# A change to a kernel

A Trainium2 kernel in Tile for eight cores. Each change is traced through the code before it is run; then its result is given, and at the end why.

## The inputs

From the reference program:

~~~python
D_MODEL = 1024
BATCH = 1
SEQ = 1024
DEPTH = 1
CHUNK = 64
N_MEM = 256
EPS = 1e-6
ROPE_THETA = 10000.0
NEG = -1e30
A_HEADS = 4
A_DK = 64
A_DV = 2 * A_DK
A_QK_W = A_HEADS * 2 * A_DK
A_WIDTH = A_HEADS * A_DV
Q_BLOCK = 128
B_HEADS = 8
B_DH = 64
B_WIDTH = B_HEADS * B_DH
B_LEFT_CHUNKS = 8
B_MAX_REL = 256
X_HEADS = 4
X_DH = D_MODEL // X_HEADS
D_FF = -(-(8 * D_MODEL) // (3 * 256)) * 256
OFF_QA = 0
OFF_KA = OFF_QA + A_QK_W
OFF_VA = OFF_KA + A_QK_W
OFF_QB = OFF_VA + A_WIDTH
OFF_KB = OFF_QB + B_WIDTH
OFF_VB = OFF_KB + B_WIDTH
OFF_GA = OFF_VB + B_WIDTH
OFF_GB = OFF_GA + D_MODEL
IN_COLS = OFF_GB + D_MODEL
kernel_name = "hybrid_diffattn_chunkband_memxattn_swiglu"
_drawn_inputs = setup_float32
def setup_float32(seed: int = 0) -> dict:
    key = jax.random.key(0)
    ks = jax.random.split(key, 24)
    nrm = lambda k, shape, sc: jax.random.normal(k, shape, jnp.float32) * sc
    gain = lambda k, shape: 1.0 + 0.05 * jax.random.normal(k, shape, jnp.float32)
    L = DEPTH
    return {
        "x": nrm(ks[0], (BATCH, SEQ, D_MODEL), 1.0),
        "mem": nrm(ks[1], (BATCH, N_MEM, D_MODEL), 1.0),
        "norm_mix_g": gain(ks[2], (L, D_MODEL)),
        "w_in": nrm(ks[3], (L, D_MODEL, IN_COLS), D_MODEL ** -0.5),
        "lam_q1": nrm(ks[4], (L, A_DK), 0.1),
        "lam_k1": nrm(ks[5], (L, A_DK), 0.1),
        "lam_q2": nrm(ks[6], (L, A_DK), 0.1),
        "lam_k2": nrm(ks[7], (L, A_DK), 0.1),
        "subln_g": gain(ks[8], (L, A_DV)),
        "rel_bias": nrm(ks[9], (L, B_HEADS, 2 * B_MAX_REL + 1), 0.1),
        "w_up_a": nrm(ks[10], (L, A_WIDTH, D_MODEL), A_WIDTH ** -0.5),
        "w_up_b": nrm(ks[11], (L, B_WIDTH, D_MODEL), B_WIDTH ** -0.5),
        "w_out": nrm(ks[12], (L, D_MODEL, D_MODEL), D_MODEL ** -0.5),
        "norm_cross_g": gain(ks[13], (L, D_MODEL)),
        "norm_mem_g": gain(ks[14], (L, D_MODEL)),
        "w_cq": nrm(ks[15], (L, D_MODEL, D_MODEL), D_MODEL ** -0.5),
        "w_ckv": nrm(ks[16], (L, D_MODEL, 2 * D_MODEL), D_MODEL ** -0.5),
        "w_co": nrm(ks[17], (L, D_MODEL, D_MODEL), D_MODEL ** -0.5),
        "norm_ffn_g": gain(ks[18], (L, D_MODEL)),
        "w_gate_up": nrm(ks[19], (L, D_MODEL, 2 * D_FF), D_MODEL ** -0.5),
        "w_down": nrm(ks[20], (L, D_FF, D_MODEL), D_FF ** -0.5),
        "norm_final_g": gain(ks[21], (D_MODEL,)),
    }
def setup_float32(seed=0):
    import zlib
    import numpy as np
    out = dict(_drawn_inputs(seed))
    spreads = {}
    factors = {'lam_k1': 4.019,
     'lam_q2': 4.261,
     'rel_bias': 8.0,
     'norm_cross_g': 8.0,
     'norm_mem_g': 7.287,
     'norm_ffn_g': 8.0}
    for name, (base, spread) in spreads.items():
        noise = np.random.default_rng([zlib.crc32(name.encode()), seed]).standard_normal(out[name].shape)
        drawn = base * np.exp(spread * noise) if base else spread * noise
        out[name] = __import__('jax').numpy.asarray(drawn.astype(out[name].dtype))
    for name, factor in factors.items():
        out[name] = (out[name] * factor).astype(out[name].dtype)
    return out
def setup_inputs():
    return {k: jnp.asarray(v).astype(jnp.bfloat16) for k, v in setup_float32(0).items()}
~~~

## The kernel

This version passes the check below. Parts that the changes do not touch are left out, as marked.

~~~python
import numpy as np
import ml_dtypes
from concourse import mybir, bass
I32 = mybir.dt.int32
BF = mybir.dt.bfloat16
H = mybir.dt.float16
FR = mybir.dt.float32r
F32 = mybir.dt.float32
ACTF = mybir.ActivationFunctionType
ALU = mybir.AluOpType
AX = mybir.AxisListType
NEG = -1e30
EPS = 1e-6
LAM_INIT = 0.8 - 0.6
def input_shard_spec():
    return {"rel_bias": (None, ("core_a", "core_b", "hbm"), None)}
def _consts():
    eye = np.eye(128, dtype=np.float32)
    anti = eye[::-1].copy()
    mask = np.zeros((128, 128), np.float32)
    mask[:64, 64:] = NEG
    cm = np.concatenate([eye, anti, mask], axis=1).astype(ml_dtypes.bfloat16)
    inv = 1.0 / (10000.0 ** (np.arange(0, 64, 2, dtype=np.float32) / 64))
    ang = np.arange(1024, dtype=np.float32)[None, :] * inv[:, None]
    c, s = np.cos(ang), np.sin(ang)
    tab = np.stack([np.concatenate([c, c], 0), np.concatenate([s, -s], 0)], axis=1)
    return cm, np.ascontiguousarray(tab).astype(np.float16)
def kernel(tc, ins, outs):
    nc = tc.nc
    G8 = [list(range(8))]
    out = outs[0]
    x, mem, w_in = ins["x"], ins["mem"], ins["w_in"]
    cm_np, tab_np = _consts()
    cm_d = nc.inline_tensor(cm_np, name="cm_const")
    tab_d = nc.inline_tensor(tab_np, name="tab_const")
    def kp(w, n0=None, n1=None):
        a = w[0].rearrange("(k p) n -> p k n", p=128)
        return a if n0 is None else a[:, :, n0:n1]
    P = tc.tile_pool(name="P", bufs=1)
    pp = P.__enter__()
    PS = tc.tile_pool(name="PS", bufs=1, space=bass.MemoryType.PSUM)
    ps = PS.__enter__()
    def big():
        return ps.tile([128, 1024], F32, tag="big", bufs=2, name="big")
    def sm():
        return ps.tile([128, 512], F32, tag="sm", bufs=4, name="sm")
    def pst(dt):
        return ps.tile([128, 1024], dt, tag="sm", bufs=4, name="pst")
    def wtile(name, dt=BF):
        return pp.tile([128, 8, 1024], dt, tag="W", bufs=8, name=name)
    xall = wtile("xall")
    Win = wtile("Win")
    hT = wtile("hT")
    WinB, WinH = Win[:], Win[:].bitcast(H)
    W_qk, W_vv, W_kv = WinH[:, :, 0:256], WinH[:, :, 256:448], WinH[:, :, 704:960]
    W_ups, W_out, W_cq, W_co = (wtile(n) for n in ("W_ups", "W_out", "W_cq", "W_co"))
    CH = [(i * 512, min(512, 2816 - i * 512)) for i in range(6)]
    W_gu = {}
    Gr = pp.tile([128, 8, 256], H, name="Gr")
    yAr = pp.tile([128, 8, 128], H, name="yAr")
    yBr = pp.tile([128, 8, 64], H, name="yBr")
    KVr = pp.tile([128, 8, 512], H, name="KVr")
    rs_all = pp.tile([128, 8, 1], F32, name="rs_all")
    cm = pp.tile([128, 384], BF, name="cm")
    ident, anti, maskA = cm[:, 0:128], cm[:, 128:256], cm[:, 256:384]
    id16 = pp.tile([128, 128], H, name="id16")
    id2 = pp.tile([128, 128], BF, name="id2")
    idr = pp.tile([128, 128], FR, name="idr")
    id2r = pp.tile([128, 128], FR, name="id2r")
    ones = pp.tile([128, 128], H, name="ones")
    onec = pp.tile([128, 1], BF, name="onec")
    grow = pp.tile([32, 128], BF, name="grow")
    gf = pp.tile([128, 4, 8], F32, name="gf")
    gh = pp.tile([128, 8], F32, name="gh")
    xoT = pp.tile([128, 8, 128], BF, name="xoT")
    x1T = pp.tile([128, 8, 128], FR, name="x1T")
    subg = pp.tile([128, 1], BF, name="subg")
    subf = pp.tile([128, 1], F32, name="subf")
# ... lines 79 to 84 stand in the diff
    ep = EP.__enter__()
    tab = ep.tile([64, 2, 1024], H, name="tab")
    rb = ep.tile([128, 1024], H, name="rb")
    x_own = ep.tile([128, 1024], BF, tag="xo", name="x_own")
    rs_own = ep.tile([128, 1], F32, name="rs_own")
    e1 = ep.tile([1, 768], BF, name="e1")
    TB = ep.tile([128, 640], BF, name="TB")
    QA = ep.tile([128, 1024], H, name="QA")
    KA = ep.tile([128, 1024], H, name="KA")
    QB = ep.tile([128, 1024], H, name="QB")
    KB = ep.tile([128, 1024], H, name="KB")
    NMA = ep.tile([128, 8, 65], H, name="NMA")
    NMB = ep.tile([128, 8], H, name="NMB")
    VV = ep.tile([128, 8, 194], H, name="VV")
    yB_s = ep.tile([128, 8, 64], H, name="yB_s")
    mT = ep.tile([128, 8, 256], BF, tag="mg", name="mT")
    mraw = ep.tile([128, 2, 1024], BF, tag="mr", name="mraw")
    rbm = ep.tile([128, 256], H, name="rbm")
    DR = tc.tile_pool(name="DR", bufs=1, space=bass.MemoryType.DRAM)
# ... lines 104 to 138 stand in the diff
    def load_gu(j):
# ... lines 140 to 158 stand in the diff
        w = pool["s"].tile([128, 3, n], F32, tag="nw", bufs=3, name="nw")
        wi_ = w[:].bitcast(I32)
        nc.vector.tensor_scalar(w[:, 0], m, 256.0 * eps, None, ALU.add)
        nc.vector.tensor_scalar(wi_[:, 1], wi_[:, 0], 1, None, ALU.logical_shift_right)
        nc.vector.tensor_scalar(wi_[:, 1], wi_[:, 1], -1.0, float(0x5F3759DF), ALU.mult, ALU.add)
        for c in (3.0, 12.0):
            dst = w[:, 1] if c == 3.0 else y
            if n == 1:
                nc.vector.scalar_tensor_tensor(w[:, 2], w[:, 1], w[:, 0], w[:, 1], ALU.mult, ALU.mult)
            else:
                nc.vector.tensor_tensor(w[:, 2], w[:, 1], w[:, 1], ALU.mult)
                nc.vector.tensor_tensor(w[:, 2], w[:, 2], w[:, 0], ALU.mult)
            nc.vector.scalar_tensor_tensor(dst, w[:, 2], c, w[:, 1], ALU.subtract, ALU.mult)
    def transp(src, dst, ev):
        p = pst(BF)
        for k in range(8):
# ... lines 175 to 250 stand in the diff
        while c < hi:
            n = min(hi, (c // step + 1) * step)
            yield c, n
            c = n
    def max_A(t):
        w = (t + 1) * 128
        p = big()
        for a, b in pieces(0, w):
            nc.tensor.matmul(p[:, a:b], QA[:, t * 128:(t + 1) * 128], KA[:, a:b], start=True, stop=(b != w))
        nc.tensor.matmul(p[:, w - 128:w], ident, maskA, start=False, stop=True)
        nc.vector.tensor_reduce(NMA[:, t, 64:65], p[:, 0:w], AX.X, ALU.max, negate=True)
    def max_B(t):
        k0 = max(0, t - 4)
        w = (t + 1 - k0) * 128
        p = big()
        for a, b in pieces(0, w):
            nc.tensor.matmul(p[:, a:b], QB[:, t * 128:(t + 1) * 128], KB[:, k0 * 128 + a:k0 * 128 + b], start=True, stop=False)
        for kt in range(k0, t + 1):
            d = t - kt
            o = (kt - k0) * 128
            nc.tensor.matmul(p[:, o:o + 128], TB[:, d * 128:(d + 1) * 128], anti, start=False, stop=(o + 128 == w or (o + 128) % 512 == 0))
        nc.vector.tensor_reduce(NMB[:, t:t + 1], p[:, 0:w], AX.X, ALU.max, negate=True)
    def v_proj(t):
        p = sm()
# ... lines 275 to 304 stand in the diff
        nc.vector.tensor_tensor(KV_s[:, 0:256], p[:, 0:256], rbm[:], ALU.mult)
        p = sm()
        for t in range(2):
            for k in range(8):
                nc.tensor.matmul(p[:, t * 128:(t + 1) * 128], mT[:, k, t * 128:(t + 1) * 128], W_kv[:, k, 128:256], start=(k == 0), stop=(k == 7))
# ... lines 310 to 331 stand in the diff
        for a, b in pieces(0, w):
            nc.tensor.matmul(p[:, a:b], KA[:, kt * 128:(kt + 1) * 128], QA[:, kt * 128 + a:kt * 128 + b], start=True, stop=(a != 0))
        nc.tensor.matmul(p[:, 0:128], maskA, ident, start=False, stop=True)
        nc.scalar.activation(PTA[kt][:, :], p[:, 0:w], ACTF.Exp, scale=0.125)
    def st_B(kt):
        w = 128 * (min(kt + 4, 7) - kt + 1)
        p = big()
        for a, b in pieces(0, w):
            nc.tensor.matmul(p[:, a:b], KB[:, kt * 128:(kt + 1) * 128], QB[:, kt * 128 + a:kt * 128 + b], start=True, stop=False)
            nc.tensor.matmul(p[:, a:b], anti, TB[:, a:b], start=False, stop=True)
        nc.scalar.activation(PTB[kt][:, :], p[:, 0:w], ACTF.Exp, scale=0.125)
    def g_proj(ab, hh):
        hs = slice(hh * 512, hh * 512 + 512)
        p = sm()
        for k in range(8):
# ... lines 347 to 353 stand in the diff
            o = (t - kt) * 128
            nc.tensor.matmul(p[:, 0:129], PTA[kt][:, o:o + 128], VV[:, kt, 0:129], start=(kt == 0), stop=(kt == t))
        rs = ep.tile([128, 1], F32, tag="rs", bufs=4, name="rs")
        nc.vector.reciprocal(rs[:], p[:, 0:1])
        nc.vector.tensor_scalar(yA_s[:, t, :], p[:, 1:129], rs[:], None, ALU.mult)
    def pv_B(t):
        p = sm()
        k0 = max(0, t - 4)
        for kt in range(k0, t + 1):
            o = (t - kt) * 128
            nc.tensor.matmul(p[:, 0:65], PTB[kt][:, o:o + 128], VV[:, kt, 129:194], start=(kt == k0), stop=(kt == t))
        rs = ep.tile([128, 1], F32, tag="rs", bufs=4, name="rs")
        nc.vector.reciprocal(rs[:], p[:, 64:65])
# ... lines 367 to 391 stand in the diff
    load_gu(3)
    DR.__exit__(None, None, None)
    EP.__exit__(None, None, None)
    col.__exit__(None, None, None)
    LP = tc.tile_pool(name="L", bufs=1, reuse_waits="tile")
    lp = LP.__enter__()
    pool["s"] = lp
    every = lp.tile([128, 8, 1024], BF, name="every")
    rs_ev = lp.tile([128, 8, 1], F32, name="rs_ev")
    W_dn = []
    wd = ins["w_down"][0].rearrange("(k p) n -> p k n", p=128)
    def load_dn():
        a = len(W_dn)
        b = min(a + 8, 22)
        w = wtile("W_dn")
        m = (a + b) // 2
        for c, d in ((a, m), (m, b)):
            nc.sync.dma_start(out=w[:, c - a:d - a, :], in_=wd[:, c:d, :])
        W_dn.extend(w[:, i, :] for i in range(b - a))
    l2 = lp.tile([128, 2, 64], F32, name="l2")
    nc.vector.tensor_tensor(l2[:, 0], lamt[:, 0], lamt[:, 1], ALU.mult)
    nc.vector.tensor_tensor(l2[:, 1], lamt[:, 2], lamt[:, 3], ALU.mult)
    nc.vector.tensor_reduce(lam[:, 0:2], l2[:], AX.X, ALU.add)
    nc.scalar.activation(lam[:, 2:4], lam[:, 0:2], ACTF.Exp)
    nc.vector.tensor_tensor(lam[:, 4:5], lam[:, 3:4], lam[:, 2:3], ALU.subtract)
    nc.vector.tensor_scalar(lam[:, 5:6], lam[:, 4:5], -LAM_INIT, None, ALU.add)
    nc.vector.tensor_scalar(subf[:], subg[:], 1.0 - LAM_INIT, None, ALU.mult)
    o32 = lp.tile([128, 4, 128], H, tag="s0", name="o32")
    osq = lp.tile([128, 4, 128], F32, tag="s1", name="osq")
    dgo = lp.tile([128, 4, 128], H, tag="s2", name="dgo")
    yT = lp.tile([128, 8, 128], H, tag="s3", name="yT")
    wtmp = lp.tile([128, 12], F32, name="wtmp")
    yv = yAr[:].rearrange("p (h c) f -> p h c f", c=2)
    nc.vector.scalar_tensor_tensor(o32[:], yv[:, :, 1], lam[:, 5:6], yv[:, :, 0], ALU.mult, ALU.add)
    nc.vector.tensor_tensor(osq[:], o32[:], o32[:], ALU.mult)
    nc.vector.tensor_reduce(wtmp[:, 0:4], osq[:], AX.X, ALU.add)
    nc.vector.tensor_scalar(wtmp[:, 4:8], wtmp[:, 0:4], 2.0, None, ALU.mult)
    rsqrt_(wtmp[:, 8:12], wtmp[:, 4:8], EPS, 4)
    for h in range(4):
        nc.vector.tensor_scalar(dgo[:, h], id16[:], wtmp[:, 8 + h:9 + h], None, ALU.mult)
    pt = sm()
    for h in range(4):
        nc.tensor.matmul(pt[:, h * 128:(h + 1) * 128], o32[:, h, :], dgo[:, h], start=True, stop=True)
    nc.scalar.activation(yT[:, 0:4, :], pt[:].rearrange("p (h f) -> p h f", h=4), ACTF.Copy, scale=subf[:])
    pt = pst(H)
    ybf = yBr[:].rearrange("p r f -> p (r f)")
    for h in range(4):
        nc.tensor.transpose(pt[:, h * 128:(h + 1) * 128], ybf[:, h * 128:(h + 1) * 128], id16[:])
    nc.vector.tensor_copy(yT[:, 4:8, :], pt[:, 0:512].rearrange("p (h f) -> p h f", h=4))
    def v3(ap, k=4):
        return ap.rearrange("p (k f) -> p k f", k=k)
    mgT = lp.tile([128, 8, 128], H, tag="s4", name="mgT")
    m1 = lp.tile([128, 8, 128], H, tag="s5", name="m1")
    m2 = lp.tile([128, 8, 128], H, tag="s6", name="m2")
    pu2 = big(), big()
    for s_ in range(2):
        p = pu2[s_]
        for c in range(8):
            for k in range(4):
                nc.tensor.matmul(p[:, c * 128:(c + 1) * 128], W_ups[:, s_ * 4 + k, c * 128:(c + 1) * 128], yT[:, s_ * 4 + k, :], start=(k == 0), stop=(k == 3))
            step = 4 if s_ == 0 else 2
            if c % step == step - 1:
                c0 = c + 1 - step
                mo = (m1, m2)[s_]
                nc.vector.scalar_tensor_tensor(mo[:, c0:c + 1], Gr[:, c0:c + 1, s_ * 128:(s_ + 1) * 128], 1.0, v3(p[:, c0 * 128:(c + 1) * 128], step), ALU.add, ALU.mult)
                if s_ == 1:
                    nc.vector.tensor_tensor(mgT[:, c0:c + 1], m1[:, c0:c + 1], m2[:, c0:c + 1], ALU.add)
    load_gu(4)
    st = lp.tile([128, 16], F32, name="st")
    def resid(idm, baseT, W, actT, hh, late=(6, 7)):
        p = sm()
        nc.tensor.matmul(p[:], idm, baseT[:, hh * 4:hh * 4 + 4, :], start=True, stop=False)
        ks = [k for k in range(8) if k not in late]
        for grp in (ks, list(late)):
            for c in range(4):
                for k in grp:
                    cc_ = hh * 4 + c
                    nc.tensor.matmul(p[:, c * 128:(c + 1) * 128], W[:, k, cc_ * 128:(cc_ + 1) * 128], actT[:, k, :], start=False, stop=(grp is not ks and c == 3 and k == late[-1]))
        return p
    def after(p, hh, gain, sqs, cps, xg, sq, xT):
        nc.vector.tensor_tensor(xg[:, hh * 4:hh * 4 + 4], v3(p[:]), gain[:, hh * 4:hh * 4 + 4].unsqueeze(2).to_broadcast([128, 4, 128]), ALU.mult)
        nc.scalar.activation(sq[:, hh * 4:hh * 4 + 4], v3(p[:]), ACTF.Square, scale=sqs)
        nc.scalar.activation(xT[:, hh * 4:hh * 4 + 4], v3(p[:]), ACTF.Copy, scale=cps)
    def stats(sq, y):
        p = sm()
        for k in range(8):
            nc.tensor.matmul(p[:, 0:1], sq[:, k, :], onec[:], start=(k == 0), stop=(k == 7))
        rsqrt_(y, p[:, 0:1], EPS)
    xg = lp.tile([128, 8, 128], H, tag="s7", name="xg")
    sq = lp.tile([128, 8, 128], BF, tag="s8", name="sq")
    for hh in range(2):
        p = resid(id2[:], xoT, W_out, mgT, hh)
        after(p, hh, gh, 0.25, 0.5, xg, sq, x1T)
    load_gu(5)
# ... lines 486 to 492 left out
    rc = st[:, 0:1]
    def cq_blocks(cs):
        tl = {c: sm() for c in cs}
        for grp in (range(0, 6), range(6, 8)):
            for c in cs:
                for k in grp:
                    nc.tensor.matmul(tl[c][:, 0:128], W_cq[:, k, c * 128:(c + 1) * 128], xg[:, k, :], start=(k == 0), stop=(k == 7))
        for c in cs:
            if c % 2:
                nc.scalar.copy(qT[:, c, :], tl[c][:, 0:128])
            else:
                nc.vector.tensor_copy(qT[:, c, :], tl[c][:, 0:128])
    def score(h):
        o = h * 256
        for c2 in range(2):
            nc.tensor.matmul(sc[:, o:o + 256], qT[:, h * 2 + c2, :], KVr[:, h * 2 + c2, 0:256], start=(c2 == 0), stop=(c2 == 1))
        nc.vector.tensor_reduce(cmx[:, h:h + 1], sc[:, o:o + 256], AX.X, ALU.max, negate=True)
        nc.vector.tensor_scalar(cmx[:, 4 + h:5 + h], cmx[:, h:h + 1], st[:, 1:2], None, ALU.mult)
        nc.scalar.activation(pc[:, h, :], sc[:, o:o + 256], ACTF.Exp, bias=cmx[:, 4 + h:5 + h], scale=st[:, 1:2], accum_out=cmx[:, 8 + h:9 + h])
        nc.vector.reciprocal(cmx[:, 12 + h:13 + h], cmx[:, 8 + h:9 + h])
        d = lp.tile([128, 128], H, tag="dgh", bufs=2, name="dgh")
        nc.vector.tensor_scalar(d[:], id16[:], cmx[:, 12 + h:13 + h], None, ALU.mult)
        return d
    def attend(h, d):
        pt = sm()
        for m in range(2):
            nc.tensor.matmul(pt[:, m * 128:(m + 1) * 128], pc[:, h, m * 128:(m + 1) * 128], d[:], start=True, stop=True)
        nc.scalar.copy(pT[:, h * 2:h * 2 + 2, :], v3(pt[:, 0:256], 2))
        for c2 in range(2):
            o = (h * 2 + c2) * 128
            for m in range(2):
                nc.tensor.matmul(po[:, o:o + 128], KVr[:, h * 2 + c2, 256 + m * 128:384 + m * 128], pT[:, h * 2 + m, :], start=(m == 0), stop=(m == 1))
        nc.vector.tensor_copy(oT[:, h * 2:h * 2 + 2, :], v3(po[:, h * 256:(h + 1) * 256], 2))
    cq_blocks([0, 1, 2])
    stats(sq, rc)
    nc.vector.tensor_scalar(st[:, 1:2], rc, 1.0 / 16, None, ALU.mult)
    cq_blocks([3])
    d0 = score(0)
    cq_blocks([4, 5])
    d1 = score(1)
    attend(0, d0)
    cq_blocks([6, 7])
    d2 = score(2)
    attend(1, d1)
    d3 = score(3)
    attend(2, d2)
    attend(3, d3)
    load_dn()
    x2T = lp.tile([128, 8, 128], FR, name="x2T")
    xf = lp.tile([128, 8, 128], H, tag="s4", name="xf")
    sq2 = lp.tile([128, 8, 128], BF, tag="s8", name="sq2")
    for hh in range(2):
        p = resid(idr[:], x1T, W_co, oT, hh)
        after(p, hh, gf[:, 3], 0.5, 1.0, xf, sq2, x2T)
    load_dn()
    aT = lp.tile([128, 22, 128], BF, name="aT")
    rbf = lp.tile([128, 128], F32, name="rbf")
    dgf = lp.tile([128, 128], H, name="dgf")
    for j in range(6):
        o, n = CH[j]
        nb = n // 128
        pgu = sm(), sm()
        for u, p in enumerate(pgu):
            for cb in range(nb):
                for k in range(8):
                    nc.tensor.matmul(p[:, cb * 128:(cb + 1) * 128], W_gu[j][:, k, u, cb * 128:(cb + 1) * 128], xf[:, k, :], start=(k == 0), stop=(k == 7))
            if j == 0 and u == 0:
                stats(sq2, st[:, 2:3])
                nc.vector.tensor_scalar(dgf[:], id16[:], st[:, 2:3], None, ALU.mult)
                pb_ = sm()
                nc.tensor.matmul(pb_[:, 0:128], ones[:], dgf[:], start=True, stop=True)
                nc.scalar.copy(rbf[:], pb_[:, 0:128])
        pg, pu = (v3(p[:, 0:n], nb) for p in pgu)
        if j == 0:
            load_dn()
        rbb = rbf[:].unsqueeze(1).to_broadcast([128, nb, 128])
        gs = lp.tile([128, 4, 128], H, tag="gs", bufs=2, name="gs")
        ur = lp.tile([128, 4, 128], BF, tag="ur", bufs=2, name="ur")
        th = lp.tile([128, 4, 128], H, tag="th", bufs=2, name="th")
        sg = lp.tile([128, 4, 128], BF, tag="sg", bufs=2, name="sg")
        nc.vector.tensor_tensor(gs[:, 0:nb], pg, rbb, ALU.mult)
        nc.scalar.activation(th[:, 0:nb], gs[:, 0:nb], ACTF.Tanh, scale=0.5)
# ... lines 575 to 580 stand in the diff
    for hh in range(2):
        cs = slice(hh * 512, hh * 512 + 512)
        for k in range(22):
            nc.tensor.matmul(p3[:, cs], aT[:, k, :], W_dn[k][:, cs], start=(k == 0), stop=(k == 21))
            if k == 8:
# ... lines 586 to 601 stand in the diff
~~~

## The check

Each version is built for the chip and then run in the instruction-level simulator with its race detector on. The run must end, and the outputs must be finite and agree with the reference within bounds. A version can fail by a data race, a semaphore race, a deadlock, NaN or inf, wrong values, a read of memory that it has not written, or a refusal by the build. The simulator fills memory that was never written with NaN and refuses most reads of bytes that still belong to an earlier tile. Tile gives a tile its slot at its first write; tiles of one tag take their slots in the order in which the code first writes them, while other ready work may be reordered; a deadlock over slots is found when the kernel is built.

## Change 1, to the kernel above

~~~diff
--- before.py
+++ after.py
@@ -79,6 +79,9 @@
     gfin = pp.tile([128, 1024], BF, name="gfin")
     lamt = pp.tile([128, 4, 64], BF, name="lamt")
     lam = pp.tile([128, 8], F32, name="lam")
+    EN = mybir.EngineType
+    MS = tc.manual_schedule(engines={EN.PE, EN.Activation, EN.DVE, EN.SP})
+    MS.__enter__()
     col = tc.collective(replica_groups=G8, shared_outs=[rs_all[:], Gr[:], yAr[:], yBr[:], KVr[:]], sems=5)
     cc = col.__enter__()
     EP = tc.tile_pool(name="E", bufs=1)
@@ -104,35 +107,42 @@
     dr = DR.__enter__()
     extd = dr.tile([1, 768], BF, name="extd")
     gated = dr.tile([8, 16], H, name="gated")
+    gate32 = dr.tile([1, 1], F32, name="gate32")
     pid_a = nc.scalar.partition_id()
     nc.scalar.dma_start(out=x_own[:], in_=x[0, bass.ds(pid_a * 128, 128), :])
-    nc.scalar.dma_start(out=cm[:], in_=cm_d[:, :])
-    for t in range(4):
+    nc.gpsimd.dma_start(out=cm[:], in_=cm_d[:, :])
+    for i, n in enumerate(["norm_mix_g", "norm_mem_g", "norm_cross_g", "norm_ffn_g"]):
+        nc.gpsimd.dma_start(out=grow[i * 8:(i + 1) * 8, :], in_=ins[n][0].rearrange("(k p) -> k p", p=128))
+    nc.gpsimd.dma_start(out=e1[:, 0:384], in_=ins["rel_bias"][0, :, 129:513])
+    nc.gpsimd.dma_start(out=tab[:], in_=tab_d[:, :, :])
+    for t in range(3):
         nc.sync.dma_start(out=xall[:, t, :], in_=x[0, t * 128:(t + 1) * 128, :])
     pid = nc.sync.partition_id()
+    nc.sync.dma_start(out=xall[:, 3, :], in_=x[0, 384:512, :])
     wi = w_in[0].rearrange("(k p) n -> p k n", p=128)
     for i, off in enumerate([0, 1536, 512, 2048]):
         nc.sync.dma_start(out=WinB[:, :, i * 64:(i + 1) * 64], in_=wi[:, :, bass.ds(pid * 64 + off, 64)])
+    nc.sync.dma_start(out=gate32[0:1, 0:1], in_=rs_own[0:1, :])
     for t in range(4, 8):
         nc.sync.dma_start(out=xall[:, t, :], in_=x[0, t * 128:(t + 1) * 128, :])
-    for i, n in enumerate(["norm_mix_g", "norm_mem_g", "norm_cross_g", "norm_ffn_g"]):
-        nc.scalar.dma_start(out=grow[i * 8:(i + 1) * 8, :], in_=ins[n][0].rearrange("(k p) -> k p", p=128))
-    nc.scalar.dma_start(out=e1[:, 0:384], in_=ins["rel_bias"][0, :, 129:513])
-    nc.scalar.dma_start(out=tab[:], in_=tab_d[:, :, :])
     nc.sync.dma_start(out=WinB[:, :, 256:384], in_=wi[:, :, bass.ds((pid // 2) * 128 + 1024, 128)])
     nc.sync.dma_start(out=WinB[:, :, 384:448], in_=wi[:, :, bass.ds(pid * 64 + 2560, 64)])
+    nc.sync.dma_start(out=extd[:], in_=e1[:])
     wk = ins["w_ckv"][0].rearrange("(k p) n -> p k n", p=128)
     for t in range(2):
         nc.sync.dma_start(out=mraw[:, t, :], in_=mem[0, t * 128:(t + 1) * 128, :])
+    ea = extd[:]
+    nc.sync.dma_start(out=TB[:], in_=bass.AP(tensor=ea.tensor, offset=ea.offset, ap=[[1, 128], [1, 640]]))
     nc.sync.dma_start(out=WinB[:, :, 704:832], in_=wk[:, :, bass.ds(pid * 128, 128)])
     nc.sync.dma_start(out=WinB[:, :, 832:960], in_=wk[:, :, bass.ds(pid * 128 + 1024, 128)])
     nc.sync.dma_start(out=WinB[:, :, 448:576], in_=wi[:, :, bass.ds(pid * 128 + 3072, 128)])
     nc.sync.dma_start(out=WinB[:, :, 576:704], in_=wi[:, :, bass.ds(pid * 128 + 4096, 128)])
-    nc.sync.dma_start(out=W_ups[:, 0:4, :], in_=kp(ins["w_up_a"]))
-    nc.sync.dma_start(out=W_ups[:, 4:8, :], in_=kp(ins["w_up_b"]))
     def load_w(W, n):
-        for a in (0, 4):
-            nc.sync.dma_start(out=W[:, a:a + 4, :], in_=kp(ins[n])[:, a:a + 4, :])
+        for a in (0, 2, 4, 6):
+            nc.sync.dma_start(out=W[:, a:a + 2, :], in_=kp(ins[n])[:, a:a + 2, :])
+    for i, n in enumerate(["w_up_a", "w_up_b"]):
+        for a in (0, 2):
+            nc.sync.dma_start(out=W_ups[:, i * 4 + a:i * 4 + a + 2, :], in_=kp(ins[n])[:, a:a + 2, :])
     load_w(W_out, "w_out")
     load_w(W_cq, "w_cq")
     load_w(W_co, "w_co")
@@ -140,19 +150,22 @@
         o, n = CH[j]
         W_gu[j] = wtile(f"W_gu{j}").rearrange("p k (u n) -> p k u n", u=2)
         for u in range(2):
-            nc.sync.dma_start(out=W_gu[j][:, :, u, 0:n], in_=kp(ins["w_gate_up"], u * 2816 + o, u * 2816 + o + n))
-    load_gu(0)
+            for a in (0, 4):
+                nc.sync.dma_start(out=W_gu[j][:, a:a + 4, u, 0:n], in_=kp(ins["w_gate_up"], u * 2816 + o, u * 2816 + o + n)[:, a:a + 4])
+    epst = pp.tile([128, 2], F32, name="epst")
+    nc.vector.memset(ones[:], 1.0)
+    nc.vector.memset(onec[:], 1.0)
+    nc.vector.memset(epst[:, 0:1], EPS)
+    nc.vector.memset(epst[:, 1:2], 4 * EPS)
     nc.vector.memset(QA[:], 0.0)
     nc.vector.memset(KA[:], 0.0)
     nc.vector.memset(QB[:], 0.0)
     nc.vector.memset(KB[:], 0.0)
-    nc.vector.memset(KA[64:65, :], 1.0)
-    nc.vector.memset(KB[0:1, :], 1.0)
+    nc.gpsimd.memset(KA[64:65, :], 1.0)
+    nc.gpsimd.memset(KB[0:1, :], 1.0)
     nc.vector.memset(NMA[:], 0.0)
     nc.vector.memset(VV[:, :, 0:1], 1.0)
     nc.vector.memset(VV[:, :, 193:194], 1.0)
-    nc.vector.memset(ones[:], 1.0)
-    nc.vector.memset(onec[:], 1.0)
     nc.vector.tensor_copy(id16[:], ident)
     pool = {"s": ep}
     def rsqrt_(y, m, eps, n=1):
@@ -175,76 +188,88 @@
             nc.tensor.transpose(p[:, k * 128:(k + 1) * 128], src[:, k * 128:(k + 1) * 128], ident)
         pr = p[:].rearrange("p (k f) -> p k f", k=8)
         if ev == "both":
-            nc.scalar.copy(dst[:, 0:4, :], pr[:, 0:4])
-            nc.vector.tensor_copy(dst[:, 4:8, :], pr[:, 4:8])
+            nc.scalar.copy(dst[:, 0:3, :], pr[:, 0:3])
+            nc.vector.tensor_copy(dst[:, 3:8, :], pr[:, 3:8])
         else:
             nc.scalar.copy(dst[:, :, :], pr)
     junk = ep.tile([128, 1024], BF, tag="junk", bufs=1, name="junk")
-    ms0 = ep.tile([128, 4], F32, name="ms0")
-    nc.scalar.activation(junk[:], x_own[:], ACTF.Square, scale=0.5, accum_out=ms0[:, 0:1])
-    rsqrt_(rs_own[:], ms0[:, 0:1], EPS)
-    inc = cc.remote_dma_broadcast_einops(rs_all[:], rs_own[:], remote_sem=cc.sems[4], repeat="R p f -> S p R f")
-    cc.wait_inc(cc.sems[4], inc, acquire=[rs_all[:]])
-    pg_ = sm()
-    nc.tensor.matmul(pg_[:, 0:32], grow[:], ident[0:32, 0:32], start=True, stop=True)
-    nc.vector.tensor_copy(gf[:].rearrange("p a k -> p (a k)"), pg_[:, 0:32])
-    for k in range(8):
-        nc.vector.tensor_scalar(W_qk[:, k], WinB[:, k, 0:256], gf[:, 0, k:k + 1], None, ALU.mult)
+    ms0 = ep.tile([128, 8], F32, name="ms0")
+    nc.scalar.activation(ms0[:, 7:8], epst[:, 1:2], ACTF.Sqrt)
+    p = sm()
+    nc.tensor.matmul(p[:, 0:32], grow[:], ident[0:32, 0:32], start=True, stop=True)
+    pgf = p
     pqk = []
-    for half in range(2):
-        for t in range(half * 4, half * 4 + 4):
-            transp(xall[:, t, :], hT[:, :, t * 128:(t + 1) * 128], "both")
+    dgs = ep.tile([128, 8, 128], H, tag="ys", name="dgs")
+    def proj(half):
         hs = slice(half * 512, half * 512 + 512)
         p = big()
         pqk.append(p)
         for blk in range(2):
             for k in range(8):
                 nc.tensor.matmul(p[:, blk * 512:(blk + 1) * 512], W_qk[:, k, blk * 128:(blk + 1) * 128], hT[:, k, hs], start=(k == 0), stop=(k == 7))
-    load_gu(1)
-    dgs = ep.tile([128, 8, 128], H, tag="ys", name="dgs")
+    for t in range(3):
+        transp(xall[:, t, :], hT[:, :, t * 128:(t + 1) * 128], "both")
+        if t == 0:
+            nc.vector.tensor_copy(gf[:].rearrange("p a k -> p (a k)"), pgf[:, 0:32])
+            nc.vector.tensor_copy(e1[:, 384:768], e1[:, 383:384].to_broadcast([1, 384]))
+            nc.vector.tensor_scalar(e1[:], e1[:], 8.0, None, ALU.mult)
+    nc.scalar.activation(junk[:], x_own[:], ACTF.Square, scale=1.0 / 32, accum_out=ms0[:, 0:1])
+    nc.scalar.activation(ms0[:, 1:2], ms0[:, 0:1], ACTF.Sqrt, bias=epst[:, 0:1])
+    nc.vector.reciprocal(rs_own[:], ms0[:, 1:2])
+    inc = cc.remote_dma_broadcast_einops(rs_all[:], rs_own[:], remote_sem=cc.sems[4], repeat="R p f -> S p R f")
+    cc.wait_inc(cc.sems[4], inc, acquire=[rs_all[:]])
+    transp(xall[:, 3, :], hT[:, :, 384:512], "both")
+    for k in range(8):
+        nc.vector.tensor_scalar(W_qk[:, k], WinB[:, k, 0:256], gf[:, 0, k:k + 1], None, ALU.mult)
+    proj(0)
+    for t in range(4, 6):
+        transp(xall[:, t, :], hT[:, :, t * 128:(t + 1) * 128], "both")
     for t in range(8):
         nc.vector.tensor_scalar(dgs[:, t], id16[:], rs_all[:, t], None, ALU.mult)
+    for t in range(6, 8):
+        transp(xall[:, t, :], hT[:, :, t * 128:(t + 1) * 128], "both")
+    load_gu(0)
+    load_gu(1)
     for hh in range(2):
         p = sm()
         nc.tensor.matmul(p[:], ones[:], dgs[:, hh * 4:hh * 4 + 4, :], start=True, stop=True)
         nc.scalar.copy(rb[:, hh * 512:(hh + 1) * 512], p[:])
-    for hh in range(2):
-        hs = slice(hh * 512, hh * 512 + 512)
-        rbb = rb[0:64, hs].unsqueeze(1).to_broadcast([64, 2, 512])
-        nc.vector.tensor_tensor(tab[:, :, hs], tab[:, :, hs], rbb, ALU.mult)
+    proj(1)
     cosT, sinT = tab[:, 0], tab[:, 1]
     for half in range(2):
         hs = slice(half * 512, half * 512 + 512)
+        rbb = rb[0:64, hs].unsqueeze(1).to_broadcast([64, 2, 512])
+        nc.vector.tensor_tensor(tab[:, :, hs], tab[:, :, hs], rbb, ALU.mult)
         for blk, (A, B) in enumerate([(QA, QB), (KA, KB)]):
             p = pqk[half][:, blk * 512:(blk + 1) * 512]
             r1 = ep.tile([64, 512], H, tag="r1", bufs=1, name="r1")
             r2 = ep.tile([64, 512], H, tag="r2", bufs=1, name="r2")
+            nc.scalar.copy(B[64:128, hs], p[64:128, :])
             nc.vector.tensor_tensor(r1[:], p[0:64, :], cosT[:, hs], ALU.mult)
             nc.vector.tensor_tensor(r2[0:32, :], p[32:64, :], sinT[32:64, hs], ALU.mult)
             nc.vector.tensor_tensor(r2[32:64, :], p[0:32, :], sinT[0:32, hs], ALU.mult)
             nc.gpsimd.tensor_tensor(A[0:64, hs], r1[:], r2[:], ALU.add)
-            nc.vector.tensor_tensor(B[64:128, hs], p[64:128, :], rb[64:128, hs], ALU.mult)
-    nc.vector.tensor_copy(e1[:, 384:768], e1[:, 383:384].to_broadcast([1, 384]))
-    nc.vector.tensor_scalar(e1[:], e1[:], 8.0, None, ALU.mult)
-    nc.gpsimd.dma_start(out=extd[:], in_=e1[:])
-    ea = extd[:]
-    nc.gpsimd.dma_start(out=TB[:], in_=bass.AP(tensor=ea.tensor, offset=ea.offset, ap=[[1, 128], [1, 640]]))
+        if half == 0:
+            for k in range(8):
+                nc.scalar.activation(W_vv[:, k], WinB[:, k, 256:448], ACTF.Copy, scale=gf[:, 0, k:k + 1])
+    for B in (QB, KB):
+        for half in range(2):
+            hs = slice(half * 512, half * 512 + 512)
+            nc.gpsimd.tensor_tensor(B[64:128, hs], B[64:128, hs], rb[64:128, hs], ALU.mult)
+    for k in range(8):
+        nc.gpsimd.tensor_scalar(WinH[:, k, 704:960], WinB[:, k, 704:960], gf[:, 1, k:k + 1], None, ALU.mult)
+    for k in range(8):
+        nc.gpsimd.tensor_scalar(WinH[:, k, 448:704], WinB[:, k, 448:704], gf[:, 0, k:k + 1], None, ALU.mult)
     nc.gpsimd.memset(TB[0:64, 0:64], NEG)
     nc.gpsimd.memset(TB[64:128, 576:640], NEG)
+    nc.gpsimd.tensor_copy(idr[:], ident)
+    nc.gpsimd.tensor_scalar(id2r[:], ident, 2.0, None, ALU.mult)
+    nc.gpsimd.tensor_scalar(id2[:], ident, 2.0, None, ALU.mult)
+    nc.gpsimd.tensor_scalar(gh[:], gf[:, 2, :], 0.5, None, ALU.mult)
     nc.gpsimd.dma_start(out=subg[:], in_=ins["subln_g"][0].rearrange("(p o) -> p o", o=1))
     for i, n in enumerate(["lam_q1", "lam_k1", "lam_q2", "lam_k2"]):
         nc.gpsimd.dma_start(out=lamt[:, i, :], in_=ins[n][0:1, :].to_broadcast([128, 64]))
     nc.gpsimd.dma_start(out=gfin[:], in_=ins["norm_final_g"].rearrange("(o d) -> o d", o=1).to_broadcast([128, 1024]))
-    nc.gpsimd.tensor_copy(idr[:], ident)
-    nc.gpsimd.tensor_scalar(id2r[:], ident, 2.0, None, ALU.mult)
-    nc.gpsimd.tensor_scalar(id2[:], ident, 2.0, None, ALU.mult)
-    nc.gpsimd.tensor_scalar(gh[:], gf[:, 2, :], 0.5, None, ALU.mult)
-    for k in range(8):
-        nc.gpsimd.tensor_scalar(WinH[:, k, 256:448], WinB[:, k, 256:448], gf[:, 0, k:k + 1], None, ALU.mult)
-    for k in range(8):
-        nc.gpsimd.tensor_scalar(WinH[:, k, 704:960], WinB[:, k, 704:960], gf[:, 1, k:k + 1], None, ALU.mult)
-    for k in range(8):
-        nc.gpsimd.tensor_scalar(WinH[:, k, 448:704], WinB[:, k, 448:704], gf[:, 0, k:k + 1], None, ALU.mult)
     PTA = [ep.tile([128, 1024 - 128 * kt], H, name=f"PTA{kt}") for kt in range(8)]
     def pieces(lo, hi, step=512):
         c = lo
@@ -275,30 +300,36 @@
         for k in range(8):
             nc.tensor.matmul(p[:, 0:192], hT[:, k, t * 128:(t + 1) * 128], W_vv[:, k, :], start=(k == 0), stop=(k == 7))
         nc.scalar.activation(VV[:, t, 1:193], p[:, 0:192], ACTF.Copy, scale=rs_all[:, t])
-    for hq in range(2):
-        for t in range(hq * 4, hq * 4 + 4):
-            v_proj(t)
-            max_A(t)
-    for hq in range(2):
+    def aug_A(hq):
         p = sm()
         for i in range(4):
             t = hq * 4 + i
             nc.tensor.matmul(p[0:65, i * 128:(i + 1) * 128], NMA[:, t, :], ident, start=True, stop=True)
         nc.scalar.copy(QA[64:65, hq * 512:(hq + 1) * 512], p[64:65, :])
-    for t in range(2):
-        nc.scalar.activation(junk[:], mraw[:, t, :], ACTF.Square, scale=0.5, accum_out=ms0[:, t + 1:t + 2])
+    def aug_B(hq):
+        p = sm()
+        for i in range(4):
+            t = hq * 4 + i
+            nc.tensor.matmul(p[0:1, i * 128:(i + 1) * 128], NMB[:, t:t + 1], ident, start=True, stop=True)
+        nc.scalar.copy(QB[0:1, hq * 512:(hq + 1) * 512], p[0:1, :])
     yA_s = ep.tile([128, 8, 128], H, tag="ys", name="yA_s")
     rsm = ep.tile([128, 2], F32, name="rsm")
+    dgm = ep.tile([128, 2, 128], H, name="dgm")
+    def mem_stats():
+        for t in range(2):
+            nc.scalar.activation(junk[:], mraw[:, t, :], ACTF.Square, scale=1.0 / 32, accum_out=ms0[:, t + 2:t + 3])
+        nc.scalar.activation(ms0[:, 4:6], ms0[:, 2:4], ACTF.Sqrt, bias=epst[:, 0:1])
+        nc.vector.reciprocal(rsm[:], ms0[:, 4:6])
+        for t in range(2):
+            nc.vector.tensor_scalar(dgm[:, t], id16[:], rsm[:, t:t + 1], None, ALU.mult)
+    def mem_T():
+        for t in range(2):
+            transp(mraw[:, t, :], mT[:, :, t * 128:(t + 1) * 128], "act")
+        p = sm()
+        nc.tensor.matmul(p[:, 0:256], ones[:], dgm[:], start=True, stop=True)
+        nc.scalar.copy(rbm[:], p[:, 0:256])
     def mem_kv():
         KV_s = ep.tile([128, 512], H, tag="xo", name="KV_s")
-        rsqrt_(rsm[:], ms0[:, 1:3], EPS, 2)
-        dgm = ep.tile([128, 2, 128], H, name="dgm")
-        for t in range(2):
-            nc.vector.tensor_scalar(dgm[:, t], id16[:], rsm[:, t:t + 1], None, ALU.mult)
-            transp(mraw[:, t, :], mT[:, :, t * 128:(t + 1) * 128], "act")
-        p = sm()
-        nc.tensor.matmul(p[:, 0:256], ones[:], dgm[:], start=True, stop=True)
-        nc.scalar.copy(rbm[:], p[:, 0:256])
         p = sm()
         for k in range(8):
             nc.tensor.matmul(p[:, 0:256], W_kv[:, k, 0:128], mT[:, k, :], start=(k == 0), stop=(k == 7))
@@ -310,22 +341,26 @@
             nc.scalar.activation(KV_s[:, 256 + t * 128:384 + t * 128], p[:, t * 128:(t + 1) * 128], ACTF.Copy, scale=rsm[:, t:t + 1])
         inc = cc.remote_dma_broadcast_einops(KVr[:], KV_s[:], remote_sem=cc.sems[3], repeat="R p f -> S p R f")
         cc.wait_inc(cc.sems[3], inc, acquire=[KVr[:]])
-    for t in range(8):
-        max_B(t)
-        if t == 1:
-            transp(x_own, xoT, "act")
-        if t == 3:
-            mem_kv()
-    for hq in range(2):
-        p = sm()
-        for i in range(4):
-            t = hq * 4 + i
-            nc.tensor.matmul(p[0:1, i * 128:(i + 1) * 128], NMB[:, t:t + 1], ident, start=True, stop=True)
-        nc.scalar.copy(QB[0:1, hq * 512:(hq + 1) * 512], p[0:1, :])
-    G_s = ep.tile([128, 8, 256], H, tag="mg", name="G_s")
-    PTB3 = ep.tile([128, 3, 640], H, tag="mr", name="PTB_lo")
-    PTB = [PTB3[:, kt, :] for kt in range(3)]
-    PTB += [ep.tile([128, 128 * (min(kt + 4, 7) - kt + 1)], H, name=f"PTB{kt}") for kt in range(3, 8)]
+    for t in range(4):
+        v_proj(t)
+    mem_stats()
+    for t in range(4):
+        v_proj(4 + t)
+        max_A(t)
+    mem_T()
+    transp(x_own, xoT, "act")
+    nc.scalar.activation(ms0[:, 6:7], epst[:, 1:2], ACTF.Exp)
+    for t in range(4, 8):
+        max_A(t)
+    aug_A(0)
+    aug_A(1)
+    PTB = []
+    def PTB_tiles():
+        lo = ep.tile([128, 3, 640], H, tag="mr", name="PTB_lo")
+        PTB.extend(lo[:, kt, :] for kt in range(3))
+        PTB.extend(ep.tile([128, 128 * (min(kt + 4, 7) - kt + 1)], H, name=f"PTB{kt}") for kt in range(3, 8))
+        G.append(ep.tile([128, 8, 256], H, tag="mg", name="G_s"))
+    G = []
     def st_A(kt):
         w = 1024 - kt * 128
         p = big()
@@ -347,7 +382,7 @@
             nc.tensor.matmul(p[:], WinH[:, k, 448 + ab * 128:576 + ab * 128], hT[:, k, hs], start=(k == 0), stop=(k == 7))
         gt = ep.tile([128, 512], H, tag="gt", bufs=1, name="gt")
         nc.vector.tensor_tensor(gt[:], p[:], rb[:, hs], ALU.mult)
-        nc.scalar.activation(G_s[:, hh * 4:hh * 4 + 4, ab * 128:(ab + 1) * 128], gt[:].rearrange("p (s f) -> p s f", s=4), ACTF.Tanh, scale=0.5)
+        nc.scalar.activation(G[0][:, hh * 4:hh * 4 + 4, ab * 128:(ab + 1) * 128], gt[:].rearrange("p (s f) -> p s f", s=4), ACTF.Tanh, scale=0.5)
     def pv_A(t):
         p = sm()
         for kt in range(t + 1):
@@ -367,25 +402,25 @@
         nc.vector.tensor_scalar(yB_s[:, t, :], p[:, 0:64], rs[:], None, ALU.mult)
     for kt in range(8):
         st_A(kt)
-        if kt >= 4:
-            pv_A(kt - 4)
+        max_B(kt)
+        if kt == 2:
+            mem_kv()
+    aug_B(0)
+    aug_B(1)
+    PTB_tiles()
     for kt in range(8):
         st_B(kt)
-        if kt < 4:
-            pv_A(kt + 4)
-        if kt == 3:
-            inc = cc.remote_dma_broadcast_einops(yAr[:], yA_s[:], remote_sem=cc.sems[1], rearrange="R p S f -> S p R f")
-            cc.wait_inc(cc.sems[1], inc, acquire=[yAr[:]])
-        if kt >= 4:
-            pv_B(kt - 4)
-    for t in range(4, 8):
+        pv_A(kt)
+    inc = cc.remote_dma_broadcast_einops(yAr[:], yA_s[:], remote_sem=cc.sems[1], rearrange="R p S f -> S p R f")
+    cc.wait_inc(cc.sems[1], inc, acquire=[yAr[:]])
+    for t in range(8):
         pv_B(t)
     inc = cc.remote_dma_broadcast_einops(yBr[:], yB_s[:], remote_sem=cc.sems[2], rearrange="R p S f -> S p R f")
     cc.wait_inc(cc.sems[2], inc, acquire=[yBr[:]])
     for hh in range(2):
         for ab in range(2):
             g_proj(ab, hh)
-    inc = cc.remote_dma_broadcast_einops(Gr[:], G_s[:], remote_sem=cc.sems[0], rearrange="R p S f -> S p R f")
+    inc = cc.remote_dma_broadcast_einops(Gr[:], G[0][:], remote_sem=cc.sems[0], rearrange="R p S f -> S p R f")
     cc.wait_inc(cc.sems[0], inc, acquire=[Gr[:]])
     nc.sync.dma_start(out=gated[:, :], in_=Gr[0:1, :, 0:16])
     load_gu(2)
@@ -575,6 +610,7 @@
         nc.vector.tensor_tensor(ur[:, 0:nb], pu, rbb, ALU.mult)
         nc.vector.scalar_tensor_tensor(sg[:, 0:nb], th[:, 0:nb], 1.0, gs[:, 0:nb], ALU.add, ALU.mult)
         nc.vector.tensor_tensor(aT[:, j * 4:j * 4 + nb], sg[:, 0:nb], ur[:, 0:nb], ALU.mult)
+    nc.scalar.activation(st[:, 8:9], epst[:, 1:2], ACTF.Sqrt)
     p3 = big()
     ms3 = lp.tile([128, 4], F32, name="ms3")
     jk = lp.tile([128, 512], BF, tag="s3", name="jk")
@@ -586,16 +622,17 @@
                 for c in range(4):
                     cb = hh * 4 + c
                     nc.tensor.matmul(p3[:, cb * 128:(cb + 1) * 128], x2T[:, cb, :], id2r[:], start=False, stop=False)
-        nc.scalar.activation(jk[:], p3[:, cs], ACTF.Square, scale=0.25, accum_out=ms3[:, hh:hh + 1])
+        nc.scalar.activation(jk[:], p3[:, cs], ACTF.Square, scale=1.0 / 64, accum_out=ms3[:, hh:hh + 1])
     nc.vector.tensor_tensor(ms3[:, 2:3], ms3[:, 0:1], ms3[:, 1:2], ALU.add)
-    rsqrt_(ms3[:, 3:4], ms3[:, 2:3], EPS)
-    nc.vector.tensor_scalar(ms3[:, 3:4], ms3[:, 3:4], 0.5, None, ALU.mult)
+    nc.scalar.activation(ms3[:, 3:4], ms3[:, 2:3], ACTF.Sqrt, scale=4.0, bias=epst[:, 1:2])
+    nc.vector.reciprocal(ms3[:, 3:4], ms3[:, 3:4])
     yo = lp.tile([128, 1024], BF, tag="s5", name="yo")
     nc.vector.scalar_tensor_tensor(yo[:], p3[:], ms3[:, 3:4], gfin[:], ALU.mult, ALU.mult)
     with tc.collective(replica_groups=G8, shared_outs=[every[:]], sems=1) as c2:
         inc = c2.remote_dma_broadcast_einops(every[:], yo[:], remote_sem=c2.sems[0], repeat="R p f -> S p R f")
         c2.wait_inc(c2.sems[0], inc, acquire=[every[:]])
     nc.sync.dma_start(out=out[0].rearrange("(r p) f -> p r f", r=8), in_=every[:])
+    MS.__exit__(None, None, None)
     LP.__exit__(None, None, None)
     PS.__exit__(None, None, None)
     P.__exit__(None, None, None)
~~~

### Trace

1. Hunks, in order.
 - `MS = tc.manual_schedule(engines={EN.PE, EN.Activation, EN.DVE, EN.SP})` is entered before the collective and left at the end.
 - A DRAM tile `gate32` [1,1] F32 is added. Small loads move from the ACT queue to GpSimd. `gate32 <- rs_own`, `extd <- e1` and `TB <- extd` are now issued from SP among the early loads. Weight loads are split and `load_gu(0)` moves down.
 - `epst` is new; memsets move, two of them to GpSimd.
 - `rs_own` now comes from Square, Sqrt and `reciprocal`. `proj` runs per half. The `e1` extension and scaling sit inside the transpose loop.
 - Rope: `B` rows are copied raw, then scaled by `rb` on GpSimd. W_vv scaling moves to ACT.
 - `aug_A`, `aug_B`, `mem_stats`, `mem_T` and `PTB_tiles` are split out, and the attention loops are reordered (tags sm, big, mr, mg, xo, ys).
 - The final norm uses Sqrt with `epst`.

2. `gate32`: DRAM, 4 bytes, F32 source and F32 destination, so no cast is needed from an HWDGE queue. The line is `nc.sync.dma_start(out=gate32[0:1, 0:1], in_=rs_own[0:1, :])`. Question: who writes `rs_own` before it? The tile is made by `rs_own = ep.tile([128, 1], F32, name="rs_own")`, which is only an allocation. Its sole printed write is `nc.vector.reciprocal(rs_own[:], ms0[:, 1:2])`, after `transp` of tiles 0 to 2, far below the DMA. The code between allocation and DMA loads x_own, cm, grow, e1, tab, xall 0..3 and WinB 0:256; none of it names `rs_own`. Dependencies are recorded per instruction as the code is traced, from each tile's access history. At the DMA that history holds no write, so no read-after-write edge exists; the later `reciprocal` only gets a write-after-read edge behind the DMA. The gate therefore waits for no write of `rs_own`, and its 4 bytes at partition 0 are unwritten.

3. Could `manual_schedule` turn this into a wait for the later write? Its argument names engines; nothing printed changes which write a read refers to. SP has a hand order, and in that order the gate follows the four WinB loads and precedes xall 4..7. If the read did wait for the reciprocal, the code would need an edge from a later line to an earlier one, and no line makes one. A little doubt about what that context does stays here.

4. `e1`: [1,768] BF. GpSimd writes `e1[:, 0:384]`. Elements 384..767 are written only by `nc.vector.tensor_copy(e1[:, 384:768], ...)`, and all 768 are multiplied by 8 by the line after it, inside `if t == 0` of the first transpose loop. The move placed `nc.sync.dma_start(out=extd[:], in_=e1[:])` above both. In traced order its RAW edge covers only the GpSimd load of 384 elements, so 384 elements (768 bytes) are read unwritten. The removed lines had the two vector operations first, then the DMA.

5. The consequence continues through `TB`: `ap=[[1, 128], [1, 640]]` reads extd[p+f], from 0 to 127+639=766. Column f of partition p touches the unwritten half when p+f is at least 384. For p=0 that starts at f=384; for p=127, at f=257. The memsets `TB[0:64, 0:64]` and `TB[64:128, 576:640]` cover only corners. `max_B` and `st_B` then feed these values to PE, and the lower half lacks the factor 8. A second read-before-write, and its bytes do reach the results.

6. Early PSUM: `pgf` takes one sm slot, transp(0) a second; `gf` is copied from `pgf` after transp(0) is evacuated. With four sm slots PE never waits on DVE work placed behind its own, so no slot cycle is formed. `pqk` holds both big slots, each until its half of rope is read; the next big is max_A(0), after rope. Closed by `bufs=2` and that order.

7. Shared tags. W: xall, Win, hT, W_ups, W_out, W_cq, W_co and W_gu0 make eight. W_gu1 needs a release; `load_gu(1)` comes after the last `transp(xall...)`, which frees xall. "ys": dgs is read before `proj(1)`, and yA_s is first written in pv_A. "xo": `transp(x_own, xoT, "act")` precedes mem_kv's KV_s. "mr": mem_T reads mraw before st_B writes PTB_lo. "mg": mT is last read in mem_kv at kt=2, before g_proj.

8. Engines and reads. GpSimd's operands `QB/KB[64:128]`, `rb` and WinH are all SBUF; PSUM is read by ACT in `nc.scalar.copy(B[64:128, hs], p[64:128, :])`. B is scaled by `rb` before max_B(0). W_vv is written by ACT at half 0, before v_proj. W_kv comes from GpSimd before mem_kv. NMB is complete after kt=7, before aug_B; G is filled by PTB_tiles before g_proj.

9. Numbers. Square with 1/32 summed over 1024 gives the mean, and `epst[:, 0:1]` adds EPS. At the end 1/64 squared is 1/4096; with scale=4.0 that is the mean of p3², plus 4·EPS, and p3 carries 2·x2 through id2r, so the quotient matches. `mem_stats` uses ms0 columns 2:4 and writes 4:6, clear of 0, 1, 6 and 7.

10. Weighing. Steps 2 and 4 are the same fault: a DMA written above the code that produces its source. The gate read comes first on SP; the e1 read follows. Both hold on every schedule, since the recorded edges allow no write to precede them. The unwritten read is met before any NaN can reach an output, so the forecast is a refused read of never-written memory, on `rs_own` first.

Verdict before the run: it reads memory that it has not written, or goes out of bounds (chance of passing: 8 in 100).

### Result

The version read memory that it had not written, or went out of bounds.

~~~text
concourse.bass_interp.WorkerFailure: Worker process crashed during simulation: 1 (exit code 1), 2 (exit code 1), 3 (exit code 1), 5 (exit code 1), 6 (exit code 1), 7 (exit code 1), 8 (exit code 1)
Worker 1 raised RuntimeError: Attempt to read data for sbuf tensor rs_own_140 (id: 38) accessed memory that's uninitialized
(The other workers' errors are in this exception's `raised`, and on stderr.)
~~~

## Trying a fix

Step 2 found this fault: `rs_own_140` in worker 1's message is the source of the `gate32` DMA, traced above its only write. Step 4's `extd <- e1` is the same slip. Both reads must follow their writes, with the later SP loads still behind the gate.

~~~diff
--- before.py
+++ after.py
@@ -123,28 +123,4 @@
     for i, off in enumerate([0, 1536, 512, 2048]):
         nc.sync.dma_start(out=WinB[:, :, i * 64:(i + 1) * 64], in_=wi[:, :, bass.ds(pid * 64 + off, 64)])
-    nc.sync.dma_start(out=gate32[0:1, 0:1], in_=rs_own[0:1, :])
-    for t in range(4, 8):
-        nc.sync.dma_start(out=xall[:, t, :], in_=x[0, t * 128:(t + 1) * 128, :])
-    nc.sync.dma_start(out=WinB[:, :, 256:384], in_=wi[:, :, bass.ds((pid // 2) * 128 + 1024, 128)])
-    nc.sync.dma_start(out=WinB[:, :, 384:448], in_=wi[:, :, bass.ds(pid * 64 + 2560, 64)])
-    nc.sync.dma_start(out=extd[:], in_=e1[:])
-    wk = ins["w_ckv"][0].rearrange("(k p) n -> p k n", p=128)
-    for t in range(2):
-        nc.sync.dma_start(out=mraw[:, t, :], in_=mem[0, t * 128:(t + 1) * 128, :])
-    ea = extd[:]
-    nc.sync.dma_start(out=TB[:], in_=bass.AP(tensor=ea.tensor, offset=ea.offset, ap=[[1, 128], [1, 640]]))
-    nc.sync.dma_start(out=WinB[:, :, 704:832], in_=wk[:, :, bass.ds(pid * 128, 128)])
-    nc.sync.dma_start(out=WinB[:, :, 832:960], in_=wk[:, :, bass.ds(pid * 128 + 1024, 128)])
-    nc.sync.dma_start(out=WinB[:, :, 448:576], in_=wi[:, :, bass.ds(pid * 128 + 3072, 128)])
-    nc.sync.dma_start(out=WinB[:, :, 576:704], in_=wi[:, :, bass.ds(pid * 128 + 4096, 128)])
-    def load_w(W, n):
-        for a in (0, 2, 4, 6):
-            nc.sync.dma_start(out=W[:, a:a + 2, :], in_=kp(ins[n])[:, a:a + 2, :])
-    for i, n in enumerate(["w_up_a", "w_up_b"]):
-        for a in (0, 2):
-            nc.sync.dma_start(out=W_ups[:, i * 4 + a:i * 4 + a + 2, :], in_=kp(ins[n])[:, a:a + 2, :])
-    load_w(W_out, "w_out")
-    load_w(W_cq, "w_cq")
-    load_w(W_co, "w_co")
     def load_gu(j):
         o, n = CH[j]
@@ -217,4 +193,28 @@
     nc.scalar.activation(ms0[:, 1:2], ms0[:, 0:1], ACTF.Sqrt, bias=epst[:, 0:1])
     nc.vector.reciprocal(rs_own[:], ms0[:, 1:2])
+    nc.sync.dma_start(out=gate32[0:1, 0:1], in_=rs_own[0:1, :])
+    for t in range(4, 8):
+        nc.sync.dma_start(out=xall[:, t, :], in_=x[0, t * 128:(t + 1) * 128, :])
+    nc.sync.dma_start(out=WinB[:, :, 256:384], in_=wi[:, :, bass.ds((pid // 2) * 128 + 1024, 128)])
+    nc.sync.dma_start(out=WinB[:, :, 384:448], in_=wi[:, :, bass.ds(pid * 64 + 2560, 64)])
+    nc.sync.dma_start(out=extd[:], in_=e1[:])
+    wk = ins["w_ckv"][0].rearrange("(k p) n -> p k n", p=128)
+    for t in range(2):
+        nc.sync.dma_start(out=mraw[:, t, :], in_=mem[0, t * 128:(t + 1) * 128, :])
+    ea = extd[:]
+    nc.sync.dma_start(out=TB[:], in_=bass.AP(tensor=ea.tensor, offset=ea.offset, ap=[[1, 128], [1, 640]]))
+    nc.sync.dma_start(out=WinB[:, :, 704:832], in_=wk[:, :, bass.ds(pid * 128, 128)])
+    nc.sync.dma_start(out=WinB[:, :, 832:960], in_=wk[:, :, bass.ds(pid * 128 + 1024, 128)])
+    nc.sync.dma_start(out=WinB[:, :, 448:576], in_=wi[:, :, bass.ds(pid * 128 + 3072, 128)])
+    nc.sync.dma_start(out=WinB[:, :, 576:704], in_=wi[:, :, bass.ds(pid * 128 + 4096, 128)])
+    def load_w(W, n):
+        for a in (0, 2, 4, 6):
+            nc.sync.dma_start(out=W[:, a:a + 2, :], in_=kp(ins[n])[:, a:a + 2, :])
+    for i, n in enumerate(["w_up_a", "w_up_b"]):
+        for a in (0, 2):
+            nc.sync.dma_start(out=W_ups[:, i * 4 + a:i * 4 + a + 2, :], in_=kp(ins[n])[:, a:a + 2, :])
+    load_w(W_out, "w_out")
+    load_w(W_cq, "w_cq")
+    load_w(W_co, "w_co")
     inc = cc.remote_dma_broadcast_einops(rs_all[:], rs_own[:], remote_sem=cc.sems[4], repeat="R p f -> S p R f")
     cc.wait_inc(cc.sems[4], inc, acquire=[rs_all[:]])
~~~

The block of SP loads now stands after `reciprocal(rs_own)` and after both vector writes of `e1`, so both DMAs get edges on their sources. SP keeps its order. The gate needs only `x_own` and tiles 0 to 2 of `xall`, all loaded before it, so no cycle forms. hT now takes its W slot before W_ups, still within eight. The remaining risk is a fault elsewhere in the large change that the first one hid. Chance of passing: 77 in 100.

The patched version passed the check.

The run confirms that both DMAs now find written sources; the patched version was not run on a chip. The patch cures the fault and keeps the gate ahead of the loads behind it, giving up no part of the change. Moving only the gate, the `extd` copy and the `TB` load that reads `extd` should also mend these reads, with the other loads no longer behind the gate; that was not run.

"The gate needs only `x_own` and tiles 0 to 2" is false: `cm`, `grow` and `e1[:, 0:384]`, loaded by GpSimd, also feed work ahead of the reciprocal on DVE.

## Why change 1 failed

The deciding rule, that a read depends only on writes traced before it, comes from the code together with Tile's access-history tracking. Before the change there was no `gate32`, `rs_own` was read only by the broadcast below its `rsqrt_`, and `extd <- e1` stood below both vector lines.

On a chip (not run) the gate would copy stale bytes into `gate32`, which no printed line reads. The early `extd` copy would harm: `TB` would take stale, unscaled bias into `max_B` and `st_B`.

The trace in hindsight. Steps 2 and 4 hold and decided it, step 2 for the read that the run reported. No run tested step 4's fault alone, since the patch mended both at once.

The failing run bears on step 3's doubt about `manual_schedule`: it supplied no wait for the later write. Step 3 partly rested on a guess about that context. Steps 6 to 9 gain support from the pass of the patched version, in the simulator only.

To carry over. When an instruction is moved up or added, a DMA placed to set the issue order of a queue included, check that every byte it reads from a tile is written by a line above it, since a read gets no edge to a write traced later.
